# A change to a kernel

A Trainium2 kernel in raw Bass. Each change is traced through the code before it is run; then its result is given, and at the end why.

## The inputs

From the reference program:

~~~python
D_MODEL = 1024
BATCH = 1
SEQ = 512
DEPTH = 1
DEC_BATCH = 8
DEC_SEQ = 4
PAST_LEN = 2048
PAGE_SIZE = 128
CONV_W = D_MODEL // 2
CONV_K = 3
HEAD_DIM = 64
N_HEADS = (D_MODEL // 2) // HEAD_DIM
N_KV = 2
GROUP = N_HEADS // N_KV
ATT_W = N_HEADS * HEAD_DIM
KV_W = N_KV * HEAD_DIM
WINDOW = 128
Q_BLOCK = WINDOW
ATT_SCALE = HEAD_DIM ** -0.5
N_BRANCH = 2
IN_W = 3 * CONV_W + ATT_W + 2 * KV_W + N_BRANCH * D_MODEL
N_EXPERTS = 32
TOP_K = 4
D_FF = D_MODEL
SWIGLU_ALPHA = 1.702
SWIGLU_LIMIT = 7.0
MOE_BLOCK = 128
PLE_DIM = 256
RMS_EPS = 1e-5
kernel_name = "hybrid_gated_conv_swa_moe_step"
_drawn_inputs = setup_inputs
def setup_inputs(seed: int = 0) -> dict:
    key = jax.random.key(seed)
    ks = jax.random.split(key, 32)
    f32 = jnp.float32
    wb = min(WINDOW, PAST_LEN)
    nrm = lambda k, shape, s: jax.random.normal(k, shape, f32) * s
    gain = lambda k, shape: 1.0 + 0.01 * jax.random.normal(k, shape, f32)
    return {
        "x_prompt": nrm(ks[0], (BATCH, SEQ, D_MODEL), 1.0),
        "x_sample": nrm(ks[1], (DEC_BATCH, DEC_SEQ, D_MODEL), 1.0),
        "state_conv": nrm(ks[2], (DEPTH, DEC_BATCH, CONV_K - 1, CONV_W), 0.5),
        "cache_k": nrm(ks[3], (DEPTH, DEC_BATCH, wb, N_KV, HEAD_DIM), 1.0),
        "cache_v": nrm(ks[4], (DEPTH, DEC_BATCH, wb, N_KV, HEAD_DIM), 1.0),
        "p_prompt": nrm(ks[5], (DEPTH, BATCH, SEQ, PLE_DIM), 1.0),
        "p_sample": nrm(ks[6], (DEPTH, DEC_BATCH, DEC_SEQ, PLE_DIM), 1.0),
        "g_mix": gain(ks[7], (DEPTH, D_MODEL)),
        "w_in": nrm(ks[8], (DEPTH, D_MODEL, IN_W), D_MODEL ** -0.5),
        "conv_w": nrm(ks[9], (DEPTH, CONV_K, CONV_W), CONV_K ** -0.5),
        "sinks": nrm(ks[10], (DEPTH, N_HEADS), 0.5),
        "w_branch": nrm(ks[11], (DEPTH, N_BRANCH, CONV_W, D_MODEL), CONV_W ** -0.5),
        "w_out": nrm(ks[12], (DEPTH, D_MODEL, D_MODEL), D_MODEL ** -0.5),
        "g_ffn": gain(ks[13], (DEPTH, D_MODEL)),
        "w_router": nrm(ks[14], (DEPTH, D_MODEL, N_EXPERTS), D_MODEL ** -0.5),
        "b_router": nrm(ks[15], (DEPTH, N_EXPERTS), 0.01),
        "w_up": nrm(ks[16], (DEPTH, N_EXPERTS, D_MODEL, 2 * D_FF), D_MODEL ** -0.5),
        "b_up": nrm(ks[17], (DEPTH, N_EXPERTS, 2 * D_FF), 0.01),
        "w_down": nrm(ks[18], (DEPTH, N_EXPERTS, D_FF, D_MODEL), D_FF ** -0.5),
        "b_down": nrm(ks[19], (DEPTH, N_EXPERTS, D_MODEL), 0.01),
        "g_ple": gain(ks[20], (DEPTH, D_MODEL)),
        "w_ple_gate": nrm(ks[21], (DEPTH, D_MODEL, D_MODEL), D_MODEL ** -0.5),
        "w_ple": nrm(ks[22], (DEPTH, PLE_DIM, D_MODEL), PLE_DIM ** -0.5),
        "g_final": gain(ks[23], (D_MODEL,)),
    }
def setup_inputs(seed=0):
    import zlib
    import numpy as np
    out = dict(_drawn_inputs(seed))
    spreads = {}
    factors = {'b_up': 8.0, 'b_down': 8.0, 'g_ple': 200.0, 'g_final': 196.224}
    for name, (base, spread) in spreads.items():
        noise = np.random.default_rng([zlib.crc32(name.encode()), seed]).standard_normal(out[name].shape)
        drawn = base * np.exp(spread * noise) if base else spread * noise
        out[name] = __import__('jax').numpy.asarray(drawn.astype(out[name].dtype))
    for name, factor in factors.items():
        out[name] = (out[name] * factor).astype(out[name].dtype)
    return out
~~~

## The kernel

This version passes the check below. Parts that the changes do not touch are left out, as marked.

~~~python
import math
from contextlib import ExitStack
import numpy as np
import concourse.bass as bass
from concourse import mybir
F32 = mybir.dt.float32
F32R = mybir.dt.float32r
I32 = mybir.dt.int32
U32 = mybir.dt.uint32
ALU = mybir.AluOpType
ACT = mybir.ActivationFunctionType
AX_X = mybir.AxisListType.X
P = 128
D = 1024
KT = D // P
SEQ = 512
NSEQ, TDEC = 8, 4
TS = NSEQ * TDEC
# ... lines 19 to 21 left out
HALF = T // 2
QD = D // 4
RF = [P, P, P, P, P]
WF = [D, D, D, D, QD]
# ... lines 26 to 32 left out
NEXP, TOPK = 32, 4
FF = D
# ... lines 35 to 39 left out
CH = 2048
PP_ORDER = [4, 0, 1, 2, 3]
PP_BANK = [1, 4, 1, 1, 4]
# ... lines 43 to 50 left out
Z_CHUNKS = 9
PAIRS = 4
BR_CHUNKS = 3 * PAIRS
WO_CHUNKS = 4
WO_COL = [0, 2, 1, 3]
NM = Z_CHUNKS + BR_CHUNKS + WO_CHUNKS
UPC, DNC = 8, 4
BLK = UPC + DNC
PEEL = 3
MAXOVER = (T * TOPK - NEXP) // CAP
NB = NEXP + MAXOVER
ROWS_DUMP = T + P
PLE_CHUNKS = 4
def tiles_after(c):
    return 2 * (c + 1)
TB = tiles_after(Z_CHUNKS + BR_CHUNKS - 1) + NT
ROUT = 8
X_SLOT = [0, 1, 2, 2, 3]
R0S = 5
def build(nc, A, O):
    with ExitStack() as ctx:
        def sem(name):
            return ctx.enter_context(nc.semaphore(name))
        SB0 = (nc.sbuf_base + 31) // 32 * 32
        nc.alloc_sbuf_tensor("slab", [P, 212800 // 4], F32)
        def at(name, shape, dt, off):
            n = int(np.prod(shape[1:])) * 4
# ... lines 78 to 84 stand in the diff
        R0 = 12 * CB
        R1 = R0 + 2 * KT * T * 4
        R2 = R1 + 2 * KT * T * 4
        RC = R2 + 39680
        aTh = at("aTh", [P, KT, T], F32R, R0)
        aTl = at("aTl", [P, KT, T], F32R, R0 + KT * T * 4)
        yTh = at("yTh", [P, 2 * CT, T], F32R, R1)
        yTl = at("yTl", [P, 2 * CT, T], F32R, R1 + KT * T * 4)
        xin = at("xin", [P, NT, D], F32, R1)
        brow = at("brow", [NEXP, 3 * D], F32, R1 + NT * D * 4)
        bhi = at("bhi", [NEXP, 3 * D], F32R, XA)
        blo = at("blo", [NEXP, 3 * D], F32R, XB)
        ckrow = at("ckrow", [P, NSEQ, P], F32, XA + 12288)
        ksT = at("ksT", [P, NSEQ, P], F32, XB)
        vc = at("vc", [P, NSEQ, P], F32, XB + 12288)
        Ss = at("Ss", [P, 2, 160], F32, XB + 4096)
        PsT = at("PsT", [P, 2, P], F32, XB + 5376)
        PsN = at("PsN", [TS, 2, P], F32, XB + 6400)
        crow = at("crow", [18, CW], F32, XB + 7424)
        strow = at("strow", [16, CW], F32, R1 + 32768)
        S = at("S", [P, NH, 256], F32, XA)
        PT = at("PT", [P, 2 * NH, P], F32, XA + 8192)
        off = R2
        upP = at("upP", [P, CT, SEQ + 2], F32, off); off += (CT * (SEQ + 2) * 4 + 31) // 32 * 32
        upS = at("upS", [P, CT, NSEQ, TDEC + 2], F32, off); off += (CT * NSEQ * 6 * 4 + 31) // 32 * 32
        gmix = at("gmix", [P, D], F32, off)
# ... lines 111 to 126 left out
        wo_h = [wh[1], wh[2], wh[0], at("wo_h3", [P, CH], F32R, 8 * CB)]
        wo_l = [wl[1], wl[2], wl[0], at("wo_l3", [P, CH], F32R, 9 * CB)]
        hrow = at("hrow", [P, NT, D], F32, R0)
        mrow = at("mrow", [P, 2, D], F32, R1)
        gffn = at("gffn", [P, D], F32, R1 + 20480)
# ... lines 132 to 151 left out
        before = at("before", [P, NT, NEXP], F32, off); off += (NT * NEXP * 4 + 31) // 32 * 32
# ... lines 153 to 162 left out
        xg = at("xg", [P, D], F32, R2 + 13824)
# ... lines 164 to 167 left out
        yrow = at("yrow", [P, D], F32, R0 + 12288)
# ... lines 169 to 183 left out
        bd3 = at("bd3", [3 * NEXP, D], F32R, R2 + 13824)
# ... lines 185 to 188 left out
        pp = at("pp", [P, NT, D], F32, R2 + 17920)
        pl_h = at("pl_h", [P, CH], F32R, R1 + 8192)
        pl_l = at("pl_l", [P, CH], F32R, 3 * CB)
        prow = at("prow", [P, NT, PLE], F32, 2 * CB)
# ... lines 193 to 196 left out
        nTh = at("nTh", [P, 2, KT, P], F32R, 7 * CB)
        nTl = at("nTl", [P, 2, KT, P], F32R, 11 * CB)
        xnb = at("xnb", [P, 3, D], F32, R0)
        yl = at("yl", [P, D], F32R, R0 + 12288)
        yh = at("yh", [P, D], F32R, R0 + 16384)
        gfin = at("gfin", [P, D], F32, R0 + 20480)
        nS = at("nS", [P, KT, TS], F32, R0 + 24576)
        gple = at("gple", [P, D], F32, R0 + 26848)
        gpl4 = at("gpl4", [P, QD], F32, R0 + 33120)
        sqj = at("sqj", [P, D], F32, R2 + 5120)
# ... lines 207 to 212 left out
        gate_r = [at("gate_r0", [P, CH], F32, R1 + 16384), raw[4], raw[5], raw[6]]
        gate_l = [at(f"gate_l{g}", [P, CH], F32R, o) for g, o in enumerate((R1 + 16384, 4 * CB, 5 * CB, 6 * CB))]
        gate_h = [at(f"gate_h{g}", [P, CH], F32R, o) for g, o in enumerate((R1 + 8192, 8 * CB, 9 * CB, 10 * CB))]
        off = RC
        def small(name, shape, dt=F32):
            nonlocal off
            t = at(name, shape, dt, off)
            off += (int(np.prod(shape[1:])) * 4 + 31) // 32 * 32
# ... lines 221 to 260 left out
        m_dram = nc.dram_tensor("m_rows", (T, D), F32, kind="Internal").ap()
        h_dram = nc.dram_tensor("h_rows", (T, D), F32, kind="Internal").ap()
        bs_dram = nc.dram_tensor("bias_parts", (NEXP, 2, 3 * D), F32, kind="Internal").ap()
        landed = [sem(f"landed{s}") for s in range(BLK)]
        rounded = sem("rounded")
        split_done = sem("split_done")
        tiles_done = sem("tiles_done")
# ... lines 268 to 404 left out
        used = [7, 6, 6, 6] + [0] * 8
        @block.sync
        def _(sp):
            for i in range(NT):
                src = A["x_prompt"][0, P * i:P * i + P] if i < 4 else A["x_sample"].rearrange("n t d -> (n t) d")
                sp.dma_start(xin[0:ROWS[i], i, :], src).then_inc(x_in[i], 16)
                if i == 0:
                    sp.dma_start(gmix[:], A["g_mix"].broadcast_to([P, D])).then_inc(g_in, 16)
                    sp.dma_start(ident[:], A["c_ident"]).then_inc(g_in, 16)
                if i == 3:
                    sp.dma_start(raw[0][:], A["w_mix"][0]).then_inc(landed[0], 16)
            for c in range(1, RAW_MIX):
                sp.dma_start(raw[c][:], A["w_mix"][c]).then_inc(landed[c], 16)
            for t, n in ((negd, "c_negd"), (biass, "c_biass"), (sinks_s, "sink_rows"),
                         (cwT, "conv_cols"), (padr, "c_pad"), (tok1, "c_tok")):
                sp.dma_start(t[:], A[n]).then_inc(c_in, 16)
            sp.dma_start(sinkb[:], A["sinks"].broadcast_to([P, NH])).then_inc(c_in, 16)
            sp.dma_start(brow[:, 0:2 * FF], A["b_up"][0]).then_inc(br_in, 16)
            sp.dma_start(brow[:, 2 * FF:], A["b_down"][0]).then_inc(br_in, 16)
            sp.dma_start(ckrow[:], A["cache_k"][0].rearrange("n w g d -> w n (g d)")).then_inc(ck_in, 16)
            sp.dma_start(vc[:], A["cache_v"][0].rearrange("n w g d -> w n (g d)")).then_inc(vc_in, 16)
            sp.dma_start(strow[:], A["state_conv"][0].rearrange("n j c -> (n j) c")).then_inc(st_in, 16)
            for src, dst in (("cache_k", "k_sample"), ("cache_v", "v_sample")):
                sp.dma_start(O[dst][0][:, 0:WIN - TDEC].rearrange("n w g d -> n (w g d)"),
                             A[src][0][:, TDEC:].rearrange("n w g d -> n (w g d)")).then_inc(out_done, 16)
# ... lines 430 to 433 left out
            for c in range(RAW_MIX, NM):
                sp.wait_ge(split_done, c - RAW_MIX + 1)
                sp.dma_start(raw[c % RAW_MIX][:], A["w_mix"][c]).then_inc(landed[c % RAW_MIX], 16)
                if c == Z_CHUNKS + 4:
                    sp.wait_ge(crow_done, 1)
                    sp.dma_start(O["conv_prompt"][0, 0], crow[0:2, :]).then_inc(conv_out, 16)
                    sp.dma_start(O["conv_sample"][0].rearrange("n j c -> (n j) c"), crow[2:18, :]).then_inc(conv_out, 16)
                if c == 6:
                    sp.wait_ge(pre_act, 3)
                    sp.dma_start(O["k_prompt"][0, 0].rearrange("w g d -> w (g d)"), krow[:, 0, :]).then_inc(kv_out, 16)
                    sp.dma_start(O["v_prompt"][0, 0].rearrange("w g d -> w (g d)"), vrow[:, 3, :]).then_inc(kv_out, 16)
                    for n in range(NSEQ):
                        sp.dma_start(O["k_sample"][0, n, WIN - TDEC:].rearrange("w g d -> w (g d)"),
                                     krow[TDEC * n:TDEC * n + TDEC, 1, :]).then_inc(kv_out, 16)
                        sp.dma_start(O["v_sample"][0, n, WIN - TDEC:].rearrange("w g d -> w (g d)"),
                                     vrow[TDEC * n:TDEC * n + TDEC, 4, :]).then_inc(kv_out, 16)
            sp.wait_ge(tiles_done, tiles_after(Z_CHUNKS + BR_CHUNKS - 2))
            sp.dma_start(hrow[:, 0:4, :], A["x_prompt"][0].rearrange("(i p) d -> p i d", p=P)).then_inc(xr_in, 16)
            for j in range(4):
                sp.dma_start(hrow[TS * j:TS * j + TS, 4, 0:QD],
                             A["x_sample"].rearrange("n t d -> (n t) d")[:, QD * j:QD * j + QD]).then_inc(xr_in, 16)
            sp.wait_ge(tiles_done, tiles_after(Z_CHUNKS + BR_CHUNKS - 1))
            sp.dma_start(gffn[:], A["g_ffn"].broadcast_to([P, D])).then_inc(r_in, 16)
            sp.dma_start(wr[:], A["w_router"][0].rearrange("(k p) e -> p k e", p=P)).then_inc(r_in, 16)
            sp.dma_start(brt[:], A["b_router"].broadcast_to([P, NEXP])).then_inc(r_in, 16)
            sp.dma_start(gfc[:], A["g_ffn_cols"]).then_inc(r_in, 16)
            for j in range(4):
                sp.dma_start(gff4[TS * j:TS * j + TS], A["g_ffn"][:, QD * j:QD * j + QD].broadcast_to([TS, QD])).then_inc(r_in, 16)
# ... lines 462 to 488 stand in the diff
                    sp.dma_start(h_dram[rows], hrow[:, i, :]).then_inc(h_out, 16)
                else:
                    for j in range(4):
                        sp.dma_start(h_dram[rows, QD * j:QD * j + QD], hrow[TS * j:TS * j + TS, i, 0:QD]).then_inc(h_out, 16)
                sp.wait_ge(m_done, i + 1)
                if i < NT - 1:
                    sp.dma_start(m_dram[rows], mrow[:, i % 2, :]).then_inc(rows_out[i % 2], 16)
                else:
                    for j in range(4):
                        sp.dma_start(m_dram[rows, QD * j:QD * j + QD], mrow[TS * j:TS * j + TS, i % 2, 0:QD]).then_inc(rows_out[0], 16)
            sp.wait_ge(b_out, 32)
# ... lines 500 to 510 stand in the diff
                return sp.value_load(tabE[0:1, bass.ds(i, 1)], min_val=0, max_val=NEXP - 1)
            def body(i, first):
                e_cur, e_prev = expert_of(i), expert_of(i - 1)
                sp.wait_ge(tiles_done, TB + 1 if first else TB + 12 * i - 15)
# ... lines 515 to 527 stand in the diff
            sp.dma_start(gate_r[0][:], A["w_ple_chunks"][1]).then_inc(ple_in, 16)
            sp.wait_ge(tab_done, 1)
            end = sp.value_load(tabN[0:1, 0:1], min_val=NEXP, max_val=NEXP + MAXOVER)
            nb = sp.value_load(tabN[0:1, 1:2], min_val=NEXP - PEEL, max_val=NEXP + MAXOVER - PEEL) + PEEL
# ... lines 532 to 540 stand in the diff
            sp.wait_ge(scattered, 16 * nb - 16)
            sp.dma_start(gple[:], A["g_ple"].broadcast_to([P, D])).then_inc(gf_in, 16)
            sp.wait_ge(act_rows, SETS * nb)
            for i in range(2):
                sp.dma_start(hq[i][:], h_dram[P * i:P * i + P]).then_inc(x_in[i], 16)
            for g in (2, 3, 4):
                sp.dma_start(gate_r[g - 1][:], A["w_ple_chunks"][g]).then_inc(landed[g + 2], 16)
            sp.wait_ge(xh_done, nb + 1)
            for i in range(2, NT - 1):
                sp.dma_start(hq[i][:], h_dram[P * i:P * i + P]).then_inc(x_in[i], 16)
            for j in range(4):
                sp.dma_start(hq[4][TS * j:TS * j + TS], h_dram[SEQ:T, QD * j:QD * j + QD]).then_inc(x_in[4], 16)
            g_final = A["g_final"].rearrange("(a d) -> a d", a=1)
            sp.wait_ge(gsum_done, 1)
            sp.dma_start(gfin[:], g_final.broadcast_to([P, D])).then_inc(gf4_in, 16)
            for j in range(4):
                cols = slice(QD * j, QD * j + QD)
                sp.dma_start(gpl4[TS * j:TS * j + TS], A["g_ple"][:, cols].broadcast_to([TS, QD])).then_inc(gf4_in, 16)
                sp.dma_start(gfi4[TS * j:TS * j + TS], g_final[:, cols].broadcast_to([TS, QD])).then_inc(gf4_in, 16)
            for i in range(NT - 1):
                dst = O["y_prompt"][0, P * i:P * i + P]
                for hf in range(2):
                    cols = slice(512 * hf, 512 * hf + 512)
                    sp.wait_ge(o_done, 2 * i + hf + 1)
# ... lines 565 to 573 left out
        def _(pool):
# ... lines 575 to 579 left out
            def rows_from(index):
                nc.gpsimd.indirect_dma_start(xg[0:CAP], None, m_dram, bass.IndirectOffsetOnAxis(ap=index, axis=0),
                                             bounds_check=T - 1, oob_is_err=False).then_inc(gathered, 16)
            def gather(b):
                nc.gpsimd.tensor_copy(iug[:], rowi[:, bass.ds(b, 1)]).then_inc(pool_set, 1)
                pool.drain()
                rows_from(iug[0:CAP, 0:1])
            def rows_to(index):
                nc.gpsimd.indirect_dma_start(h_dram, bass.IndirectOffsetOnAxis(ap=index, axis=0), yrow[0:CAP], None,
                                             bounds_check=T - 1, oob_is_err=False, compute_op=ALU.add).then_inc(scattered, 16)
            def scatter(i):
                pool.wait_ge(y_done, i + 1)
                pool.wait_ge(y_side, i + 1)
                nc.gpsimd.tensor_copy(ius[:], rowi[:, bass.ds(i, 1)]).then_inc(pool_set, 1)
# ... lines 594 to 604 left out
            nb = pool.value_load(tabN[0:1, 1:2], min_val=NEXP - PEEL, max_val=NEXP + MAXOVER - PEEL) + PEEL
# ... lines 606 to 618 left out
            pool.wait_ge(scattered, 16 * nb - 32)
            scatter(nb - 2)
            pool.wait_ge(scattered, 16 * nb - 16)
        @block.scalar
        def _(act):
            def round_chunk(s, slot, land):
                act.wait_ge(landed[s], land)
                nc.scalar.activation(wh[slot][:], raw[s][:], ACT.Copy).then_inc(rounded, 1)
            def round_mix(c):
                if c >= SPL_MIX:
                    act.wait_ge(tiles_done, tiles_after(c - SPL_MIX))
                round_chunk(c % RAW_MIX, c % SPL_MIX, 16 * mix_uses(c))
            def round_wo(g):
                c = Z_CHUNKS + BR_CHUNKS + g
                if g == 0:
                    act.wait_ge(tiles_done, tiles_after(c - SPL_MIX))
                elif g == 1:
                    act.wait_ge(conv_out, 32)
                elif g == 2:
                    act.wait_ge(tiles_done, tiles_after(c - SPL_MIX - 1))
                else:
                    act.wait_ge(mg_l, KT)
                act.wait_ge(landed[c % RAW_MIX], 16 * mix_uses(c))
                nc.scalar.activation(wo_h[g][:], raw[c % RAW_MIX][:], ACT.Copy).then_inc(rounded, 1)
            def x_stat(i):
# ... lines 644 to 650 left out
                nc.scalar.activation(std[0:r, i:i + 1], ss[0:r, i:i + 1], ACT.Sqrt, scale=1.0 / D, bias=epsb[0:r, 0:1])\
# ... lines 652 to 672 left out
            def z_copy(n):
                act.wait_ge(tiles_done, n + 1)
                src = slot2(n % 2).rearrange("p (b n) -> p b n", b=2)[:, :, 0:HALF]
                if n < 2:
                    ins = nc.scalar.activation(kvT[:, n, :].rearrange("p (b n) -> p b n", b=2), src, ACT.Copy)
                elif n < 6:
                    nc.scalar.activation(qTh[:, n - 2, 0:HALF], src[:, 0, :], ACT.Copy)
                    nc.scalar.activation(qTh[:, n - 2, HALF:], src[:, 1, 0:SEQ - HALF], ACT.Copy)
                    ins = nc.scalar.activation(qS[:, n - 2, :], src[:, 1, SEQ - HALF:HALF], ACT.Copy)
                else:
                    c = n - 6
                    nc.scalar.activation(upP[:, c, 2:2 + HALF], src[:, 0, :], ACT.Copy)
                    nc.scalar.activation(upP[:, c, 2 + HALF:2 + SEQ], src[:, 1, 0:SEQ - HALF], ACT.Copy)
                    ins = nc.scalar.activation(upS[:, c, :, 2:6],
                                               src[:, 1, SEQ - HALF:HALF].rearrange("p (n t) -> p n t", t=TDEC), ACT.Copy)
# ... lines 688 to 765 left out
            for dp in range(PAIRS):
                c = Z_CHUNKS + 3 * dp
                for r in range(2):
                    for u in range(2):
                        act.wait_ge(tiles_done, tiles_after(c + r - 1) + u + 1)
# ... lines 771 to 775 left out
                        src = slot2(2 * r + u).rearrange("p (b n) -> p b n", b=2)[:, :, 0:HALF]
                        nc.scalar.activation(sg[:, u, r, :].rearrange("p (b n) -> p b n", b=2), src, ACT.Sigmoid)\
# ... lines 778 to 796 left out
            nc.scalar.activation(pl_h[:], raw[3][:], ACT.Copy).then_inc(pl_hi, 1)
# ... lines 798 to 801 left out
            def moe_stat(i):
# ... lines 803 to 809 left out
                if i < NT - 1:
                    nc.scalar.activation(std[:, i:i + 1], ss[:, i:i + 1], ACT.Sqrt, scale=1.0 / D, bias=epsb[:, 0:1])\
# ... lines 812 to 828 left out
            nc.scalar.activation(std[:, 4:5], ps[:, 0, 300:301], ACT.Sqrt, scale=1.0 / D, bias=epsb[:, 0:1]).then_inc(std_done, 1)
            def pp_copy(n):
                i = PP_ORDER[n]
                act.wait_ge(pp_mm, n + 1)
                src = ps[:, PP_BANK[n]:PP_BANK[n] + 2, :].rearrange("p b n -> p (b n)")
                nc.scalar.activation(pp[:, i, 0:WF[i]], src[:, 0:WF[i]], ACT.Copy).then_inc(pp_ev, 1)
# ... lines 835 to 837 left out
            def silu(i, up_done):
                act.wait_ge(tiles_done, up_done)
                act.wait_ge(act_rows, SETS * i)
                for b in range(SETS):
                    src = ps[:, b, :].rearrange("p (n t) -> p n t", t=2)[:, :, 0]
                    nc.scalar.activation(gl[:, 0, b, :], src, ACT.Silu, scale=ALPHA).then_inc(silu_done, 1)
            def y_copy(b, chunk_done):
                act.wait_ge(tiles_done, chunk_done)
                nc.scalar.activation(yrow[0:CAP, 0:SETS * LB].rearrange("p (b n) -> p b n", b=SETS), ps[0:CAP, 3:6, 0:LB], ACT.Copy,
                                     scale=gcol[0:CAP, bass.ds(b, 1)]).then_inc(y_done, 1)
            pp_copy(1)
            act.wait_ge(io_in, 32)
            nc.scalar.activation(bsel[:].rearrange("r b m -> r (b m)"), bself[:], ACT.Copy).then_inc(b_rnd, 1)
            pp_copy(2)
            pp_copy(3)
            pp_copy(4)
            act.wait_ge(rows_out[1], 32)
            act.wait_ge(rows_out[0], 96)
            silu(0, TB + 8)
            def body(i, first):
                if not first:
                    if not (isinstance(i, int) and i == 2):
                        act.wait_ge(scattered, 16 * i - 32)
                    y_copy(i - 2, TB + 12 * i - 4)
                silu(i, TB + 12 * i + 4)
            body(1, True)
            body(2, False)
            end = act.value_load(tabN[0:1, 0:1], min_val=NEXP, max_val=NEXP + MAXOVER)
            nb = act.value_load(tabN[0:1, 1:2], min_val=NEXP - PEEL, max_val=NEXP + MAXOVER - PEEL) + PEEL
            with act.Fori(PEEL, end) as i:
                body(i, False)
            def round_ple(g):
                if g == 1:
# ... lines 871 to 877 stand in the diff
            nc.scalar.activation(gs3[:, :, 0:NEXP], gsum[:], ACT.Copy)
            nc.scalar.activation(gs3[:, :, NEXP:2 * NEXP], gsum[:], ACT.Copy).then_inc(gs_hi, 1)
            act.wait_ge(scattered, 16 * nb - 32)
            y_copy(nb - 2, TB + 12 * nb - 4)
            nc.scalar.activation(idxf[:], padi[:, bass.ds(nb - 1, 1)], ACT.Copy)
            nc.scalar.activation(gate1[:], gcol[:, bass.ds(nb - 1, 1)], ACT.Copy)
            nc.scalar.activation(gate3[CAP:P], gside[CAP:P, :, bass.ds(nb - 1, 1)].rearrange("p s b -> p (s b)"), ACT.Copy).then_inc(pick_in, 1)
            act.wait_ge(pick_in, 1)
            act.wait_ge(gs_tr, 1)
            nc.scalar.activation(gT3[:], slot2(0)[0:3 * NEXP, 0:T], ACT.Copy).then_inc(gs_ev, 1)
            act.wait_ge(tiles_done, TB + 12 * nb)
            nc.scalar.activation(yh[0:CAP, 0:2 * LB].rearrange("p (b n) -> p b n", b=2), ps[0:CAP, 3:5, 0:LB], ACT.Copy,
                                 scale=gate1[0:CAP, 0:1]).then_inc(yh_done, 1)
            nc.scalar.activation(yh[0:CAP, 2 * LB:3 * LB], ps[0:CAP, 5, 0:LB], ACT.Copy, scale=gate1[0:CAP, 0:1]).then_inc(yh_done, 1)
            act.wait_ge(yn_done, 1)
            nc.scalar.activation(yh[0:CAP, 3 * LB:], yn[0:CAP], ACT.Copy).then_inc(yh_done, 1)
            round_ple(2)
            def in_square(i):
                w = WF[i]
                act.wait_ge(h_add, i + 1)
                nc.scalar.activation(sqj[:, 0:w], hq[i][:], ACT.Square, accum_out=sst[:, 0, i:i + 1]).then_inc(sq_in, 1)
            def in_std(i):
                act.wait_ge(sq_in, i + 1)
                if i == NT - 1:
                    act.wait_ge(folded, 2)
                src = sst[:, 0, i:i + 1] if i < NT - 1 else ps[:, 7, 0:1]
                nc.scalar.activation(stdt[:, 0, i:i + 1], src, ACT.Sqrt, scale=1.0 / D, bias=epsb[:, 0:1]).then_inc(std_in, 1)
# ... lines 905 to 913 left out
            def out_std(i):
                if i < NT - 1:
                    act.wait_ge(msum, i + 1)
                    src = sst[:, 1, i:i + 1]
                else:
                    act.wait_ge(folded, 3)
                    src = ps[:, 7, 8:9]
                nc.scalar.activation(stdt[:, 1, i:i + 1], src, ACT.Sqrt, scale=1.0 / D, bias=epsb[:, 0:1]).then_inc(std_out, 1)
# ... lines 922 to 970 left out
        def _(dve):
            def split(cnt, s, slot):
                dve.wait_ge(rounded, cnt)
                nc.vector.tensor_tensor(wl[slot][:], raw[s][:], wh[slot][:].bitcast(F32), ALU.subtract)\
# ... lines 975 to 977 left out
            def split_wo(g):
                c = Z_CHUNKS + BR_CHUNKS + g
                dve.wait_ge(rounded, c + 1)
                nc.vector.tensor_tensor(wo_l[g][:], raw[c % RAW_MIX][:], wo_h[g][:].bitcast(F32), ALU.subtract)\
# ... lines 982 to 1056 left out
            def z_mult(n):
                dve.wait_ge(tiles_done, n + 1)
                src = slot2(n % 2).rearrange("p (b n) -> p b n", b=2)[:, :, 0:HALF]
                if n < 14:
                    c = n - 10
                    dve.wait_ge(zev_act, 6 + c + 1)
                    nc.vector.tensor_tensor(upP[:, c, 2:2 + HALF], src[:, 0, :], upP[:, c, 2:2 + HALF], ALU.mult)
                    nc.vector.tensor_tensor(upP[:, c, 2 + HALF:], src[:, 1, 0:SEQ - HALF], upP[:, c, 2 + HALF:], ALU.mult)
                    nc.vector.tensor_tensor(upS[:, c, :, 2:6],
                                            src[:, 1, SEQ - HALF:HALF].rearrange("p (n t) -> p n t", t=TDEC),
                                            upS[:, c, :, 2:6], ALU.mult).then_inc(zev_dve, 1)
                else:
# ... lines 1069 to 1071 left out
                    nc.vector.tensor_tensor(v, src, v, ALU.mult).then_inc(zev_dve, 1)
# ... lines 1073 to 1096 left out
            def query_low(n):
                dve.wait_ge(zev_act, n + 1)
                src = slot2(n % 2).rearrange("p (b n) -> p b n", b=2)
                nc.vector.tensor_tensor(qTl[:, n - 2, 0:HALF], src[:, 0, 0:HALF], qTh[:, n - 2, 0:HALF].bitcast(F32),
                                        ALU.subtract)
                nc.vector.tensor_tensor(qTl[:, n - 2, HALF:], src[:, 1, 0:SEQ - HALF], qTh[:, n - 2, HALF:].bitcast(F32),
# ... lines 1103 to 1184 left out
            for dp in range(PAIRS):
# ... lines 1186 to 1192 left out
                for u in range(2):
                    d = 2 * dp + u
                    dve.wait_ge(tiles_done, tiles_after(c + 1) + u + 1)
                    dve.wait_ge(sig_g, 4 * dp + 4)
                    for r in range(2):
                        src = slot2(2 * u + r).rearrange("p (b n) -> p b n", b=2)[:, :, 0:HALF]
                        v = sg[:, u, r, :].rearrange("p (b n) -> p b n", b=2)
                        nc.vector.tensor_tensor(v, src, v, ALU.mult).then_inc(mg_step, 1)
# ... lines 1201 to 1210 left out
            nc.vector.tensor_tensor(pl_l[:], raw[3][:], pl_h[:].bitcast(F32), ALU.subtract).then_inc(pl_lo, 1)
# ... lines 1212 to 1221 left out
            def add_out(i):
                w = WF[i]
                dve.wait_ge(tiles_done, TB - NT + i + 1)
# ... lines 1225 to 1236 left out
            def route(i):
# ... lines 1238 to 1250 left out
                one = oneh[:, TOPK * i:TOPK * i + TOPK, :]
                nc.vector.tensor_tensor(one, io32[:].unsqueeze(1).broadcast_to([P, TOPK, NEXP]),
# ... lines 1253 to 1255 left out
                nc.vector.tensor_reduce(mask[0:r, i, :], one[0:r].rearrange("p k e -> p e k"), AX_X, ALU.add).then_inc(r_step, 1)
# ... lines 1257 to 1362 left out
            def linear(i):
                for b in range(SETS):
                    dve.wait_ge(silu_done, SETS * i + b + 1)
                    src = ps[:, b, :].rearrange("p (n t) -> p n t", t=2)[:, :, 1]
                    nc.vector.tensor_scalar(gl[:, 1, b, :], src, LIMIT + 1.0, 1.0 - LIMIT, ALU.min, ALU.max).then_inc(lin_done, 1)
# ... lines 1368 to 1372 left out
            def side_rows(b, chunk_done):
                dve.wait_ge(tiles_done, chunk_done)
                for g in range(SETS):
                    ins = nc.vector.tensor_scalar(yrow[32 * g:32 * g + 32, SETS * LB:], ps[CAP:P, 3 + g, 0:LB],
                                                  gside[CAP:P, g, bass.ds(b, 1)], None, ALU.mult)
                ins.then_inc(y_side, 1)
            def turn_x(b, up_done):
                dve.wait_ge(gathered, 16 * b + 16)
                if up_done is not None:
                    dve.wait_ge(tiles_done, up_done)
# ... lines 1383 to 1398 left out
            turn_x(1, TB + 8)
# ... lines 1400 to 1403 left out
            def body(i, first):
                if not first:
                    if not (isinstance(i, int) and i == 2):
                        dve.wait_ge(scattered, 16 * i - 32)
                    side_rows(i - 2, TB + 12 * i - 4)
                turn_act(acT, i - 1)
                linear(i)
                turn_x(i + 1, TB + 12 * i + 4)
# ... lines 1412 to 1415 left out
            nb = dve.value_load(tabN[0:1, 1:2], min_val=NEXP - PEEL, max_val=NEXP + MAXOVER - PEEL) + PEEL
# ... lines 1417 to 1426 left out
            turn_act(acT2, nb - 1)
# ... lines 1428 to 1430 left out
            dve.wait_ge(scattered, 16 * nb - 32)
            side_rows(nb - 2, TB + 12 * nb - 4)
# ... lines 1433 to 1437 left out
            dve.wait_ge(tiles_done, TB + 12 * nb)
# ... lines 1439 to 1441 left out
            dve.wait_ge(scattered, 16 * nb - 16)
# ... lines 1443 to 1536 left out
        def _(pe):
            mmul = nc.tensor.matmul
            def three(out, ah, al, bh, bl, first, last):
                mmul(out, ah, bh, start=first, stop=False)
# ... lines 1541 to 1568 left out
            first_half(0, 1).then_inc(tiles_done, 1)
            first_half(1, 1).then_inc(tiles_done, 1)
            def project(c, slots, tiles=(0, 1), between=()):
# ... lines 1572 to 1575 left out
                for u in tiles:
# ... lines 1577 to 1588 left out
                    ins.then_inc(tiles_done, 1)
# ... lines 1590 to 1723 left out
            for dp in range(PAIRS):
# ... lines 1725 to 1735 left out
                for u in range(2):
# ... lines 1737 to 1745 left out
                    ins.then_inc(tiles_done, 1)
            def out_rows(i):
# ... lines 1748 to 1751 left out
                if i == NT - 1:
# ... lines 1753 to 1762 left out
                    ins.then_inc(tiles_done, 1)
# ... lines 1764 to 1788 left out
                ins.then_inc(tiles_done, 1)
# ... lines 1790 to 1877 left out
            def up_chunk(k):
# ... lines 1879 to 1881 left out
                for b in range(SETS):
                    for j, g, q in groups(b):
                        ins = mmul(ps[32 * j:32 * j + 32, b, :], xT[:, k, 32 * g:32 * g + 32], raw[k][:, 512 * q:512 * q + 512],
                                   start=False, stop=(k == UPC - 1))
                ins.then_inc(tiles_done, 1)
            def down_chunk(acT, c, slot):
                for k in (2 * c, 2 * c + 1):
                    for b in range(SETS):
                        for j, g, q in groups(b):
                            side = 2 * SETS
                            a = acT[:, k, 32 * g:32 * g + 32] if k < side else acT[:, 2 * g + k - side, CAP:P]
                            ins = mmul(ps[32 * j:32 * j + 32, 3 + b, 0:LB], a, raw[slot][:, D * (k % 2) + LB * q:D * (k % 2) + LB * q + LB],
                                       start=(k == 0), stop=(k == KT - 1))
                ins.then_inc(tiles_done, 1)
# ... lines 1896 to 1903 left out
            def slot_rows(tiles):
                for i in tiles:
                    r = ROWS[i]
                    pe.wait_ge(rank_hot, i + 1)
                    for k in range(TOPK):
                        n = TOPK * i + k
                        ins = mmul(ps[:, 4, 0:2 * NB], rank1[0:r, n, :], entry[0:r, n].rearrange("p c b -> p (c b)"),
                                   start=(n == 0), stop=(n == NT * TOPK - 1))
                if i == NT - 1:
                    ins.then_inc(row_mm, 1)
            project_ple(3, (1,))
            project_ple(4)
            pe.wait_ge(pp_ev, 4)
            pe.wait_ge(tab_done, 1)
            pe.wait_ge(row1_step, 2)
            for k in range(UPC):
                pe.wait_ge(landed[k], 16 * used[k] + 16)
                if k == 0:
                    pe.wait_ge(b_rnd, 2)
                    pe.wait_ge(bup_in, 32)
                    pe.wait_ge(xh_done, 1)
                up_chunk(k)
            pe.wait_ge(pp_ev, NT)
            pe.wait_ge(ent_done, 1)
# ... lines 1928 to 1934 stand in the diff
                        pe.wait_ge(xh_done, i + 1)
                    up_chunk(l)
                pe.wait_ge(ah_done, i)
                if first:
                    pe.wait_ge(row_step, 5)
                else:
# ... lines 1941 to 1947 stand in the diff
            end = pe.value_load(tabN[0:1, 0:1], min_val=NEXP, max_val=NEXP + MAXOVER)
            nb = pe.value_load(tabN[0:1, 1:2], min_val=NEXP - PEEL, max_val=NEXP + MAXOVER - PEEL) + PEEL
            with pe.Fori(PEEL, end) as i:
                body(i, False)
            pe.wait_ge(lin_done, SETS * nb)
            pe.wait_ge(xh_done, nb + 1)
            pe.wait_ge(ah_done, nb)
# ... lines 1955 to 1961 stand in the diff
                    for i in range(NT):
                        r = ROWS[i]
                        ins = nc.tensor.transpose(slot2(0)[0:3 * NEXP, P * i:P * i + r], gs3[0:r, i, :].bitcast(F32), ident[0:r, 0:r])
                    ins.then_inc(gs_tr, 1)
            def bias_rows(t):
                if t >= 2:
                    pe.wait_ge(h_add, 1 if t == 2 else t)
                if t == NT - 1:
                    for j in range(4):
                        mmul(ps[TS * j:TS * j + TS, 6, 0:QD], gT3[:, SEQ:T].bitcast(F32),
                             bd3[:, QD * j:QD * j + QD].bitcast(F32), start=True, stop=False)
                    return
                for n in range(2):
                    mmul(ps[:, 2 * BIAS_SLOT[t] + n, :], gT3[:, P * t:P * t + P], bd3[:, 512 * n:512 * n + 512], start=True, stop=False)
            def last_rows(t):
                if t == NT - 1:
                    for y in (yh, yl):
                        for j in range(4):
                            ins = mmul(ps[TS * j:TS * j + TS, 6, 0:QD], Sel[0:CAP, SEQ:T].bitcast(F32),
                                       y[0:CAP, QD * j:QD * j + QD].bitcast(F32), start=False, stop=(y is yl))
                    ins.then_inc(bd_mm, 1)
                    return
                for n in range(2):
# ... lines 1985 to 2040 left out
                            last_rows(i + 2)
            pe.wait_ge(gs_ev, 1)
            pe.wait_ge(bd_in, 48)
            pe.wait_ge(picked, 1)
            bias_rows(0)
            bias_rows(1)
            last_rows(0)
            last_rows(1)
            n_turn(0)
            for i in range(NT):
                gates_of(i)
                if i == 2:
                    pe.wait_ge(sq_in, NT)
                    fold_sums(sst[:, 0, 4:5], ps[:, 7, 0:1])
            pe.wait_ge(sq_out, 9)
            fold_sums(ss[:, 4:5], ps[:, 7, 8:9])
OUTS = {
    "y_prompt": (1, SEQ, D), "y_sample": (NSEQ, TDEC, D), "conv_prompt": (1, 1, 2, CW), "conv_sample": (1, NSEQ, 2, CW),
    "k_prompt": (1, 1, WIN, NKV, HD), "v_prompt": (1, 1, WIN, NKV, HD),
    "k_sample": (1, NSEQ, WIN, NKV, HD), "v_sample": (1, NSEQ, WIN, NKV, HD),
}
def kernel(**inputs):
    import concourse.bacc as bacc
    from concourse.bass_utils import run_bass_kernel_spmd
# ... lines 2065 to 2071 stand in the diff
    rng = np.arange(256)
    cols = [k0 + rng] + [q0 + head[:256], q0 + head[256:]] + [b + rng for b in (CW, CW + 256, 2 * CW, 2 * CW + 256, 0, 256)]
    def chunk(w, c):
        return w[:, c].reshape(KT, P, 256).transpose(1, 0, 2).reshape(P, CH)
    mix = [chunk(w_in, c) for c in cols]
    for dp in range(PAIRS):
        mix += [chunk(w_in, g0 + D * r + 256 * dp + rng) for r in range(2)]
        mix.append(chunk(np.concatenate([w_br[0], w_br[1][head]]), 256 * dp + rng))
    mix += [chunk(w_out, 256 * g + rng) for g in WO_COL]
    arrays["w_mix"] = np.ascontiguousarray(np.stack(mix))
# ... lines 2082 to 2089 stand in the diff
    arrays |= constants()
    nc = bacc.Bacc("TRN2", target_bir_lowering=False, num_devices=1)
    A = {n: nc.dram_tensor(n, v.shape, mybir.dt.from_np(v.dtype), kind="ExternalInput").ap() for n, v in arrays.items()}
    O = {n: nc.dram_tensor(n, s, F32, kind="ExternalOutput").ap() for n, s in OUTS.items()}
    build(nc, A, O)
    r = run_bass_kernel_spmd(nc, [arrays], core_ids=[0])
    return tuple(r.results[0][n] for n in OUTS)
def constants():
    f = np.float32
    p, c = np.arange(P)[:, None], np.arange(256)[None, :]
    dist = p + WIN - c
    negd = np.where((dist >= 0) & (dist < WIN), -dist, -1e30)
    s4, h, t = p[:, 0] // 32, p[:, 0] % 32 // TDEC, p[:, 0] % TDEC
    slope = np.array(SLOPE)[h] / SCALE
    bias = np.full((P, 2, 160), -1e30)
    for a in range(2):
        for j in range(WIN):
            bias[:, a, j] = np.where(j > t, -(WIN + t - j) * slope, -1e30)
        for n in range(NSEQ):
            for u in range(TDEC):
                bias[:, a, WIN + TDEC * n + u] = np.where((4 * a + s4 == n) & (u <= t), -(t - u) * slope, -1e30)
    tok = np.repeat(P * np.arange(NT)[None, :] + p + 1, TOPK, 1)
    code = np.zeros((P, 5))
    code[:, 0] = p[:, 0] % NEXP
    code[:, 1] = CAP * (p[:, 0] // NEXP + 1)
    code[:, 2] = np.where(p[:, 0] < NEXP, CAP * LAPS, 1e9)
    code[:, 3] = p[:, 0] + NEXP + 1
    code[:, 4] = p[:, 0] + LAPS * NEXP + 1
    bsel = np.zeros((8, SETS, P))
# ... lines 2119 to 2121 left out
    out = {
        "c_fold": np.tile(np.eye(TS), (4, 1)),
        "c_ident": np.eye(P), "c_negd": negd, "c_biass": bias, "c_tok": tok, "c_code": code,
        "c_tri": p < np.arange(P)[None, :], "c_ones": np.ones((P, P)),
        "c_pad": T + 1 + p, "c_bsel": bsel.reshape(8, SETS * P),
        "c_io16": np.broadcast_to(np.arange(MAXOVER), (P, MAXOVER)), "c_io32": np.broadcast_to(np.arange(NEXP), (P, NEXP)),
        "c_iota": np.broadcast_to(np.arange(P), (P, P)),
    }
    return {k: np.ascontiguousarray(v.astype(f)) for k, v in out.items()}
~~~

## The check

Each version is built for the chip and then run in the instruction-level simulator with its race detector on. The run must end, and the outputs must be finite and agree with the reference within bounds. A version can fail by a data race, a semaphore race, a deadlock, NaN or inf, wrong values, a read of memory that it has not written, or a refusal by the build. The simulator fills memory that was never written with NaN and refuses most reads of bytes that still belong to an earlier tile.

## Change 1, to the kernel above

~~~diff
--- before.py
+++ after.py
@@ -78,7 +78,9 @@
             assert off + n <= 212800, (name, off + n)
             return nc.alloc_sbuf_tensor_at(name, shape, dt, offset=SB0 + off)
         CB = CH * 4
-        raw = [at(f"raw{s}", [P, CH], F32, s * CB) for s in range(BLK)]
+        ring = at("ring", [P, BLK * CH], F32, 0)
+        raw = [ring[:, CH * s:CH * s + CH] for s in range(BLK)]
+        pair = [ring[:, 2 * CH * s:2 * CH * s + 2 * CH] for s in range(BLK // 2)]
         wh = [at(f"wh{s}", [P, CH], F32R, (4 + s if s < 2 else 10) * CB) for s in range(3)]
         wl = [at(f"wl{s}", [P, CH], F32R, (6 + s if s < 2 else 11) * CB) for s in range(3)]
         XA, XB = 8 * CB, 10 * CB
@@ -462,27 +464,29 @@
             sp.dma_start(fold[:], A["c_fold"]).then_inc(r_in, 16)
             for t, n in ((tri, "c_tri"), (ones, "c_ones"), (code, "c_code"), (io16, "c_io16"), (io32, "c_io32")):
                 sp.dma_start(t[:], A[n]).then_inc(rc_in, 16)
-            w_up = A["w_up"][0].rearrange("e (k p) n -> e k p n", p=P)
-            w_dn = A["w_down_rows"]
+            w_up = A["w_up_pairs"]
+            w_dn = A["w_down_pairs"]
+            def one(w, e, l):
+                return w[e, l // 2][:, CH * (l % 2):CH * (l % 2) + CH]
             sp.wait_ge(split_done, 22)
-            sp.dma_start(raw[1][:], w_up[0, 1]).then_inc(landed[1], 16)
+            sp.dma_start(raw[1][:], one(w_up, 0, 1)).then_inc(landed[1], 16)
             sp.wait_ge(split_done, 23)
             sp.dma_start(prow[:, 0:4, :], A["p_prompt"][0, 0].rearrange("(i p) d -> p i d", p=P)).then_inc(p_in, 16)
             sp.dma_start(prow[0:TS, 4, :], A["p_sample"][0].rearrange("n t d -> (n t) d")).then_inc(p_in, 16)
             sp.wait_ge(split_done, 24)
             sp.dma_start(raw[3][:], A["w_ple_chunks"][0]).then_inc(ple_in, 16)
             sp.wait_ge(split_done, NM)
-            sp.dma_start(raw[0][:], w_up[0, 0]).then_inc(landed[0], 16)
+            sp.dma_start(raw[0][:], one(w_up, 0, 0)).then_inc(landed[0], 16)
             for i in range(NT):
                 if i == 1:
                     sp.wait_ge(tr_done, NT + 1)
-                    sp.dma_start(raw[2][:], w_up[0, 2]).then_inc(landed[2], 16)
+                    sp.dma_start(raw[2][:], one(w_up, 0, 2)).then_inc(landed[2], 16)
                 if i == NT - 1:
                     sp.wait_ge(tiles_done, TB)
                     sp.dma_start(iota[:], A["c_iota"]).then_inc(io_in, 16)
                     sp.dma_start(bself[:], A["c_bsel"]).then_inc(io_in, 16)
                     for m in (4, 5):
-                        sp.dma_start(raw[m][:], w_up[0, m]).then_inc(landed[m], 16)
+                        sp.dma_start(raw[m][:], one(w_up, 0, m)).then_inc(landed[m], 16)
                 rows = slice(P * i, P * i + ROWS[i])
                 sp.wait_ge(wo_ev, i + 1)
                 if i < NT - 1:
@@ -500,11 +504,11 @@
             for j in range(2):
                 sp.dma_start(bup[4 * j:4 * j + 4].bitcast(F32), bs_dram[0, j, 0:2 * FF].rearrange("(q n) -> q n", n=512)).then_inc(bup_in, 16)
             for m in (6, 7):
-                sp.dma_start(raw[m][:], w_up[0, m]).then_inc(landed[m], 16)
+                sp.dma_start(raw[m][:], one(w_up, 0, m)).then_inc(landed[m], 16)
             for c in range(DNC):
-                sp.dma_start(raw[UPC + c][:], w_dn[0, c]).then_inc(landed[UPC + c], 16)
+                sp.dma_start(raw[UPC + c][:], one(w_dn, 0, c)).then_inc(landed[UPC + c], 16)
             sp.wait_ge(pp_mm, NT)
-            sp.dma_start(raw[3][:], w_up[0, 3]).then_inc(landed[3], 16)
+            sp.dma_start(raw[3][:], one(w_up, 0, 3)).then_inc(landed[3], 16)
             def expert_of(i):
                 if isinstance(i, int):
                     return i
@@ -515,13 +519,13 @@
                 for j in range(2):
                     sp.dma_start(bup[4 * j:4 * j + 4].bitcast(F32),
                                  bs_dram[bass.ds(e_cur, 1), j, 0:2 * FF].rearrange("e (q n) -> (e q) n", n=512)).then_inc(bup_in, 16)
-                for l in range(UPC if first else BLK):
-                    sp.wait_ge(tiles_done, TB + l + 1 if first else TB + 12 * i - 16 + l + 1)
+                for l in range(0, UPC if first else BLK, 2):
+                    sp.wait_ge(tiles_done, TB + l + 2 if first else TB + 12 * i - 16 + l + 2)
                     if l < UPC:
-                        src = w_up[bass.ds(e_cur, 1), l].rearrange("e p n -> (e p) n")
+                        src = w_up[bass.ds(e_cur, 1), l // 2].rearrange("e p n -> (e p) n")
                     else:
-                        src = w_dn[bass.ds(e_prev, 1), l - UPC].rearrange("e p n -> (e p) n")
-                    sp.dma_start(raw[l][:], src).then_inc(landed[l], 16)
+                        src = w_dn[bass.ds(e_prev, 1), (l - UPC) // 2].rearrange("e p n -> (e p) n")
+                    sp.dma_start(pair[l // 2][:], src).then_inc(landed[l], 16)
             body(1, True)
             body(2, False)
             sp.wait_ge(b_rnd, 2)
@@ -532,9 +536,9 @@
             with sp.Fori(PEEL, end) as i:
                 body(i, False)
             e_prev = sp.value_load(tabE[0:1, bass.ds(nb - 1, 1)], min_val=0, max_val=NEXP - 1)
-            for l in range(DNC):
-                sp.wait_ge(tiles_done, TB + 12 * nb - 16 + l + 1)
-                sp.dma_start(raw[l][:], w_dn[bass.ds(e_prev, 1), l].rearrange("e p n -> (e p) n")).then_inc(landed[l], 16)
+            for l in range(0, DNC, 2):
+                sp.wait_ge(tiles_done, TB + 12 * nb - 16 + l + 2)
+                sp.dma_start(pair[l // 2][:], w_dn[bass.ds(e_prev, 1), l // 2].rearrange("e p n -> (e p) n")).then_inc(landed[l], 16)
             sp.wait_ge(xh_done, nb + 1)
             for g in range(3):
                 sp.dma_start(bd3[NEXP * g:NEXP * g + NEXP].bitcast(F32), bs_dram[:, g % 2, 2 * FF:]).then_inc(bd_in, 16)
@@ -871,7 +875,7 @@
                     act.wait_ge(ple_in, 32)
                     act.wait_ge(pp_mm, NT)
                 else:
-                    act.wait_ge(landed[g + 2], 16 * nb + 16)
+                    act.wait_ge(landed[g + 2], 32 if g == 3 else 16 * nb + 16)
                 nc.scalar.activation(gate_h[g - 1][:], gate_r[g - 1][:], ACT.Copy).then_inc(rounded, 1)
             round_ple(1)
             act.wait_ge(gsum_done, 1)
@@ -1928,7 +1932,8 @@
             slot_rows(range(NT))
             def body(i, first):
                 for l in range(UPC):
-                    pe.wait_ge(landed[l], 16 * used[l] + 16 * i + 16)
+                    if l % 2 == 0:
+                        pe.wait_ge(landed[l], 16 * used[l] + 16 * i + 16)
                     if l == 0:
                         pe.wait_ge(bup_in, 32 * i + 32)
                         pe.wait_ge(lin_done, SETS * i)
@@ -1941,7 +1946,8 @@
                     pe.wait_ge(y_done, i - 1)
                     pe.wait_ge(y_side, i - 1)
                 for c in range(DNC):
-                    pe.wait_ge(landed[UPC + c], 16 * i)
+                    if first or c % 2 == 0:
+                        pe.wait_ge(landed[UPC + c], 16 * i)
                     down_chunk(acT, c, UPC + c)
             body(1, True)
             body(2, False)
@@ -1955,7 +1961,8 @@
             pe.wait_ge(y_done, nb - 1)
             pe.wait_ge(y_side, nb - 1)
             for c in range(DNC):
-                pe.wait_ge(landed[c], 16 * used[c] + 16 * nb + 16)
+                if c % 2 == 0:
+                    pe.wait_ge(landed[c], 16 * used[c] + 16 * nb + 16)
                 down_chunk(acT2, c, c)
                 if c == 1:
                     pe.wait_ge(gs_lo, 1)
@@ -2065,7 +2072,7 @@
     a = {k: np.asarray(v) for k, v in inputs.items()}
     arrays = {k: np.ascontiguousarray(a[k]) for k in (
         "x_prompt", "x_sample", "state_conv", "cache_k", "cache_v", "p_prompt", "p_sample", "sinks", "g_ffn",
-        "g_mix", "g_ple", "w_router", "b_router", "w_up", "b_up", "b_down", "g_final")}
+        "g_mix", "g_ple", "w_router", "b_router", "b_up", "b_down", "g_final")}
     w_in, w_br, w_out = a["w_in"][0], a["w_branch"][0], a["w_out"][0]
     head = np.arange(NH * HD).reshape(NKV, GRP, HD).transpose(1, 0, 2).reshape(-1)
     q0, k0, g0 = 3 * CW, 3 * CW + NH * HD, 3 * CW + NH * HD + 2 * NKV * HD
@@ -2082,8 +2089,10 @@
     ple = [a["w_ple"][0].reshape(2, P, D).transpose(1, 0, 2).reshape(P, CH)]
     ple += [chunk(a["w_ple_gate"][0], 256 * g + rng) for g in range(4)]
     arrays["w_ple_chunks"] = np.ascontiguousarray(np.stack(ple))
-    arrays["w_down_rows"] = np.ascontiguousarray(
-        a["w_down"][0].reshape(NEXP, DNC, 2, P, D).transpose(0, 1, 3, 2, 4).reshape(NEXP, DNC, P, CH))
+    arrays["w_up_pairs"] = np.ascontiguousarray(
+        a["w_up"][0].reshape(NEXP, UPC // 2, 2, P, CH).transpose(0, 1, 3, 2, 4).reshape(NEXP, UPC // 2, P, 2 * CH))
+    arrays["w_down_pairs"] = np.ascontiguousarray(
+        a["w_down"][0].reshape(NEXP, DNC // 2, 4, P, D).transpose(0, 1, 3, 2, 4).reshape(NEXP, DNC // 2, P, 2 * CH))
     arrays["g_ffn_cols"] = np.ascontiguousarray(a["g_ffn"][0].reshape(KT, P).T)
     arrays["conv_cols"] = np.ascontiguousarray(a["conv_w"][0].reshape(3, CT, P).transpose(2, 0, 1))
     arrays["sink_rows"] = np.ascontiguousarray(np.tile(np.repeat(a["sinks"][0], TDEC), 4)[:, None])
~~~

### Trace

1. Hunks in order.
 - Allocation: one `ring` [P, 24576] F32 at offset 0. `raw[s]` becomes its slice of 2048 columns, and `pair[q]` a slice of 4096.
 - SP setup: `w_up` and `w_dn` become pair arrays. `one(w, e, l)` cuts a half for the block 0 loads of slots 0 to 11.
 - SP body: `l` steps by 2, waits for `l + 2`, writes `pair[l // 2]`, increments `landed[l]`.
 - SP tail: the same for `DNC`.
 - ACT `round_ple`: g == 3 waits for 32 on `landed[5]`.
 - PE body up: waits on even `l` only.
 - PE body down: waits on even `c`, or all when `first`.
 - PE tail: even `c` only.
 - Host: `w_up` dropped from the inputs, `w_up_pairs` and `w_down_pairs` built.

2. Allocation. CB = 2048 * 4 = 8192 bytes. The ring takes 12 * 8192 = 98304 bytes, exactly up to `R0 = 12 * CB`. Slice s starts at byte 8192*s, where `raw{s}` started. `pair[1]` covers bytes 16384 to 32767, which are slots 2 and 3. The ring has 12 * 2048 columns, so `pair[5]` ends at 24576. There is no space growth, and aliases such as `wh`, `prow` and `gate_l` keep their offsets.

3. Are the slices usable where tensors stood? `raw[k][:, 512 * q:512 * q + 512]` and `raw[s][:]` now index an access pattern, which slices like a tensor. `gate_r` mixes one tensor with three slices, used printed as `gate_r[g - 1][:]`. Dimension 0 steps one row of the ring and the later dimension stays inside that row, as the Trainium skill's SBUF page asks of an operand's partitions. Dtype remains F32, and start addresses are multiples of 8192 above the base. Uses of `raw` in the omitted lines are not visible.

4. Host layout, up. `w_up[0]` is [32, 1024, 2048]. Reshaped to [32, 4, 2, 128, 2048] and transposed (0,1,3,2,4), it gives [e, q, p, half, n]. Element (e, q, p, 2048*h + n) is row 128*(2q+h) + p. For l = 5, `one` takes q = 2 and columns 2048 to 4095, hence rows 640 to 767: chunk 5 of the old `(k p)` split. A pair load places half 0 in slot l and half 1 in slot l+1. The values match.

5. Host layout, down. Reshaping to [32, 2, 4, 128, 1024] gives rows 128*(4q+j) + p at columns 1024*j. Chunk c = 1 is q = 0, columns 2048 to 4095, with j = 2 and 3. `down_chunk` with c = 1 uses k = 2 and 3 at `D * (k % 2)`, columns 0 and 1024 of its slot. That agrees. For c = 3: q = 1, j = 2 and 3, k = 6 and 7, also right.

6. Source and destination shapes. `w_up[bass.ds(e_cur, 1), l // 2]` is [1, 128, 4096], merged by `(e p) n` to [128, 4096], equal to `pair[...]`. The down index `(l - UPC) // 2` is 0 for l = 8 and 1 for l = 10. In the tail `l // 2` is 0 and 1. Rows are 16 KiB contiguous, and the 128-partition outer dimension uses 16 engines with far fewer than 65,535 descriptors.

7. Does a pair load overwrite a slot still being read? Tile numbers: block 0 up gives TB+1..TB+8; body i gives up tiles TB+12i-3..TB+12i+4, then down tiles TB+12i+5..TB+12i+8 for block i-1.
 - i = 1, l = 0: wait TB+2, so up chunks 0 and 1 of block 0 have finished. l = 6: TB+8, chunks 6 and 7.
 - i = 2, l = 0: wait TB+10. Block 1's up chunks 0 and 1 are TB+9 and TB+10. l = 8: TB+18; block 0's downs 0 and 1 are TB+17 and TB+18. l = 10: TB+20, downs 2 and 3.
 - i = 10, l = 6: TB+112. Body 9's up chunks 6 and 7 are TB+111 and TB+112.
 - Tail, l = 2: TB+12nb-12. Body nb-1's up chunk 3 is TB+12(nb-1)-3+3 = TB+12nb-12.
 Each wait is for the later reader of the pair. The TensorE page states that matmuls complete in program order, so the earlier reader is finished too.

8. Can PE read before data lands? `landed` counts, with `used = [7, 6, 6, 6] + zeros` (25 chunks over four slots give 7, 6, 6, 6).
 - `landed[0]`: 7 uses, one block 0 load, one per body. PE body 1 waits 112+32 = 144 = 16*9, which is 7+1+1. Right.
 - `landed[2]` at body 1: 96+32 = 128 = 16*8, 6+1+1. It covers slot 3, which chunk 3 reads with no wait of its own.
 - `landed[8]`: single load 16, body 2 pair 32. PE body 1 waits 16, body 2 waits 32.
 - Chunks 9 and 11 in body 1 came by single loads with own increments; `if first or c % 2 == 0` keeps those waits.
 - Tail `landed[0]`: 7 + 1 + (nb-1) + 1 = nb+8, and the wait is 112+16nb+16. Equal. `landed[2]`: nb+7 against 96+16nb+16. Equal.
 The increment of 16 comes from a single DMA spanning both slots, so the full count means both halves landed.

9. Could the first block's odd slots be missed? The block 0 PE loop is unchanged and waits on every `landed[k]` at `16 * used[k] + 16`. SP gives each of slots 0 to 7 one single increment; slot 3's comes after `pp_mm`, before body 1. Pair 1 of body 1 needs TB+4, which follows PE's read of slot 3, itself behind `landed[3]`. The two writes to slot 3 are therefore ordered.

10. `round_ple` counts. `landed[4]` and `landed[6]`: one single load, nb-1 pair loads, one gate load, total nb+1, wait 16nb+16. `landed[5]`: one single load plus one gate load, 32, with no pair increment. PE had already waited for the first 16, and SP issues the gate load after `act_rows`, far later, so only the gate load can complete the count. The gate write into slot 5 follows the last pair write through PE's `landed[4]` wait, its matmuls, then `act_rows, SETS * nb`. Ordered.

11. Can the later waits close a cycle? In body i, pair l of up waits for tiles of body i-1, which PE issues before needing block i. Down pair l = 8 in body i waits for body i-1's downs; their weights came in body i-1 of SP, already issued. The `bup` wait TB+12i-15 is unchanged and below the first pair's TB+12i-14. In the tail, l = 2 waits for an up tile of body nb-1, whose loads are all issued. No instruction waits for something behind it on SP.

12. Names. `A["w_up"]` and `A["w_down_rows"]` have no remaining printed reader, while `a["w_up"]` on the host is still taken from `inputs`. Local `one` in the sync block is separate from `one` in DVE's `route`. Omitted lines 430 to 433 could not be checked.

13. Weighing. Layouts, release waits, landed counts and the gate count all close with numbers. The riskiest access is the write of slot l+1 by `sp.dma_start(pair[l // 2][:], src)`, closed by the `+ l + 2` wait. Its read without an odd wait is closed by `pe.wait_ge(landed[l], 16 * used[l] + 16 * i + 16)` on the even slot. What remains is hidden uses of `raw` or `w_up`. The forecast is that the version runs to the end with matching outputs.

Verdict before the run: it passes the check (chance of passing: 93 in 100).

### Result

The version passed the check. It also gave the right result on a Trainium2 chip.

## Why change 1 passed

A near version read memory that it had not written, or went out of bounds:

~~~text
RuntimeError: Attempt to read data for sbuf tensor raw0_49 (id: 7) accessed memory that's potentially conflicting with
  - pair0_61 (line 79, 
~~~

From that version to this one:

~~~diff
--- before.py
+++ after.py
@@ -79,6 +79,7 @@
             return nc.alloc_sbuf_tensor_at(name, shape, dt, offset=SB0 + off)
         CB = CH * 4
-        raw = [at(f"raw{s}", [P, CH], F32, s * CB) for s in range(BLK)]
-        pair = [at(f"pair{s}", [P, 2 * CH], F32, 2 * s * CB) for s in range(BLK // 2)]
+        ring = at("ring", [P, BLK * CH], F32, 0)
+        raw = [ring[:, CH * s:CH * s + CH] for s in range(BLK)]
+        pair = [ring[:, 2 * CH * s:2 * CH * s + 2 * CH] for s in range(BLK // 2)]
         wh = [at(f"wh{s}", [P, CH], F32R, (4 + s if s < 2 else 10) * CB) for s in range(3)]
         wl = [at(f"wl{s}", [P, CH], F32R, (6 + s if s < 2 else 11) * CB) for s in range(3)]
@@ -875,5 +876,5 @@
                     act.wait_ge(pp_mm, NT)
                 else:
-                    act.wait_ge(landed[g + 2], 16 * nb + 16)
+                    act.wait_ge(landed[g + 2], 32 if g == 3 else 16 * nb + 16)
                 nc.scalar.activation(gate_h[g - 1][:], gate_r[g - 1][:], ACT.Copy).then_inc(rounded, 1)
             round_ple(1)
~~~

The easiest place to break was the name under which paired bytes are read. SP writes `pair[l // 2][:]`, while PE reads the same bytes as `raw[k]` and `raw[slot]`. Here both are slices of one tensor, `ring = at("ring", [P, BLK * CH], F32, 0)`, so the write and the read name the same allocation.

The near version placed `raw{s}` and `pair{s}` as separate tensors over the same bytes. Its run stopped on a read of `raw0_49`, reported as "potentially conflicting with" `pair0_61`. The message is cut off; the read is likely PE's first use of `raw[0]` after SP's `pair[0]` load. The rule comes from the check's text and the message: most reads of bytes still belonging to another tensor are refused, however well semaphores order the accesses.

The versions also differ in `round_ple`. With pair loads only even slots count up, so `landed[5]` gets one single load and one gate load, 32 in all. The near version's `16 * nb + 16` is 528 at the smallest nb, 32, so that wait could not have been met. The near run stopped before showing this; the hang is not run. `32 if g == 3` meets it.

Slot reuse holds by the `l + 2` waits, and a pair's 16 arrives only when its one DMA has landed in full, as the DMA page states.

The trace in hindsight. The forecast was right, but the naming risk was not closed: steps 2 and 3 checked bytes, slicing and dtype of `ring`, never that a read under `raw` must share the tensor written through `pair`. Steps 7, 8 and 10 closed the ordering and the `landed[5]` count correctly. Step 11 is false at i = 2: "their weights came in body i-1 of SP". Body 1 on SP runs only `UPC` slots; block 0's down weights came from the earlier `raw[UPC + c]` single loads. Its conclusion stands, since those were already issued. Steps 3 and 12 left hidden uses of `raw` and `w_up` open; the passing run settles that none breaks the build or the check.

To carry over. When one DMA is made to fill several buffers that are read separately, check that the wide and narrow views are slices of one allocation, and recount every semaphore whose slot no longer gets its own increment.
